# A change to a kernel

A Trainium2 kernel in Tile for eight cores. Each change is traced through the code before it is run; then its result is given, and at the end why.

## The inputs

From the reference program:

~~~python
D_MODEL = 1024
BATCH = 1
SEQ = 512
DEPTH = 2
DN_HEADS = 4
DN_HEAD_DIM = 128
DN_WIDTH = DN_HEADS * DN_HEAD_DIM
DN_CONV = 4
DN_CHUNK = 64
SWA_HEADS = 8
SWA_HEAD_DIM = 64
SWA_WIDTH = SWA_HEADS * SWA_HEAD_DIM
DILATED_CONFIGS = ((128, 1), (512, 4), (2048, 16))
ATTN_BLOCK = 128
ROPE_THETA = 500000.0
ROPE_DIM = SWA_HEAD_DIM // 4
D_MIX = DN_WIDTH + SWA_WIDTH
IN_SPLITS = (3 * DN_WIDTH, DN_WIDTH, DN_HEADS, DN_HEADS, SWA_WIDTH, SWA_WIDTH, SWA_WIDTH)
IN_WIDTH = sum(IN_SPLITS)
D_FF = 2816
FFN_CONV = 3
NORM_EPS = 1e-6
kernel_name = "hymba_style_deltanet_dilated_swa_convglu"
_drawn_inputs = setup_float32
def setup_float32(seed: int = 0) -> dict:
    key = jax.random.key(0)
    ks = jax.random.split(key, 16)
    f32 = jnp.float32
    def normal(k, shape, scale):
        return jax.random.normal(k, shape, f32) * scale
    def gain(k, shape):
        return 1.0 + 0.02 * jax.random.normal(k, shape, f32)
    x = normal(ks[0], (BATCH, SEQ, D_MODEL), 1.0)
    pre_mix_norm = gain(ks[1], (DEPTH, D_MODEL))
    w_in = normal(ks[2], (DEPTH, D_MODEL, IN_WIDTH), D_MODEL ** -0.5)
    dn_conv = normal(ks[3], (DEPTH, DN_CONV, 3 * DN_WIDTH), DN_CONV ** -0.5)
    dn_a_log = jnp.log(jax.random.uniform(ks[4], (DEPTH, DN_HEADS), f32, 1.0, 16.0))
    dt = jnp.exp(jax.random.uniform(ks[5], (DEPTH, DN_HEADS), f32, math.log(1e-3), math.log(1e-1)))
    dn_dt_bias = dt + jnp.log(-jnp.expm1(-dt))
    dn_out_norm = gain(ks[6], (DEPTH, DN_HEAD_DIM))
    w_out = normal(ks[7], (DEPTH, D_MIX, D_MODEL), D_MIX ** -0.5)
    post_mix_norm = gain(ks[8], (DEPTH, D_MODEL))
    pre_ffn_norm = gain(ks[9], (DEPTH, D_MODEL))
    ffn_up = normal(ks[10], (DEPTH, D_MODEL, 2 * D_FF), D_MODEL ** -0.5)
    ffn_conv = normal(ks[11], (DEPTH, FFN_CONV, 2 * D_FF), FFN_CONV ** -0.5)
    ffn_conv_bias = normal(ks[12], (DEPTH, 2 * D_FF), 0.02)
    ffn_down = normal(ks[13], (DEPTH, D_FF, D_MODEL), D_FF ** -0.5)
    post_ffn_norm = gain(ks[14], (DEPTH, D_MODEL))
    return {"x": x, "pre_mix_norm": pre_mix_norm, "w_in": w_in, "dn_conv": dn_conv,
            "dn_a_log": dn_a_log, "dn_dt_bias": dn_dt_bias, "dn_out_norm": dn_out_norm,
            "w_out": w_out, "post_mix_norm": post_mix_norm, "pre_ffn_norm": pre_ffn_norm,
            "ffn_up": ffn_up, "ffn_conv": ffn_conv, "ffn_conv_bias": ffn_conv_bias,
            "ffn_down": ffn_down, "post_ffn_norm": post_ffn_norm}
def setup_float32(seed=0):
    import zlib
    import numpy as np
    out = dict(_drawn_inputs(seed))
    spreads = {}
    factors = {'post_ffn_norm': 3.162}
    for name, (base, spread) in spreads.items():
        noise = np.random.default_rng([zlib.crc32(name.encode()), seed]).standard_normal(out[name].shape)
        drawn = base * np.exp(spread * noise) if base else spread * noise
        out[name] = __import__('jax').numpy.asarray(drawn.astype(out[name].dtype))
    for name, factor in factors.items():
        out[name] = (out[name] * factor).astype(out[name].dtype)
    return out
def setup_inputs():
    return {k: jnp.asarray(v).astype(jnp.bfloat16) for k, v in setup_float32(0).items()}
~~~

## The kernel

This version passes the check below. Parts that the changes do not touch are left out, as marked.

~~~python
import numpy as np
import ml_dtypes
import concourse.bass as bass
from concourse import mybir
BF = mybir.dt.bfloat16
F32 = mybir.dt.float32
ALU = mybir.AluOpType
ACT = mybir.ActivationFunctionType
# ... lines 9 to 15 stand in the diff
def input_shard_spec():
    return {"x": (None, MESH, None), "ffn_down": (None, MESH, None)}
def _consts():
    i = np.arange(128)
    ident = np.eye(128)
# ... lines 21 to 24 left out
    incl_t = (i[:, None] <= i[None, :]).astype(np.float32)
# ... lines 26 to 32 left out
    pos = np.arange(512, dtype=np.float64)
# ... lines 34 to 46 left out
    mult = ((d >= 0) & (d <= 128)).astype(int) + ((d >= 0) & (d % 4 == 0)) + ((d >= 0) & (d % 16 == 0))
    bias = np.where(mult > 0, 8.0 * np.log(np.maximum(mult, 1)), -240000.0)
# ... lines 49 to 52 left out
    return tobf(ident), tobf(c1), tobf(c2), f32(c3), f32(cf)
def kernel(tc, ins, outs):
    nc = tc.nc
    c0n, c1n, c2n, c3n, cfn = _consts()
    pools = [tc.sbuf_pool(name="cst", bufs=1), tc.sbuf_pool(name="wk", bufs=1), tc.sbuf_pool(name="sm", bufs=1),
             tc.psum_pool(name="ps", bufs=2)]
    cst, wkp, smp, psp = [p.__enter__() for p in pools]
# ... lines 60 to 66 stand in the diff
            tag = tag or alias.get(name, name)
            return wkp.tile(shape, dt, name=name, tag=tag, bufs=4 if tag in ("ge", "cv") else 2 if tag in two else 1)
    def sm(w, name, dt=F32):
        return smp.tile([128, w], dt, name=name, tag=name, bufs=1)
    def ps(tag, shape, dt=F32, name="ps"):
        return psp.tile(shape, dt, name=name, tag=tag)
    def bc(ap, shape):
        return ap.to_broadcast(shape)
    def dep(inst, on):
        tc.add_manual_dep(inst.ins, on.ins.name, mybir.DependencyInfo(mybir.DependencyClass.Sync, mybir.DependencyReason.DATA), reason="load pacing")
        return inst
    V, T, G = nc.vector, nc.tensor, nc.gpsimd
# ... lines 79 to 89 left out
    A.dma_start = staticmethod(nc.scalar.dma_start)
    def nosync(inst, names):
        for n in names:
            tc.add_manual_dep(inst.ins, n, mybir.DependencyInfo(mybir.DependencyClass.NoSync, mybir.DependencyReason.DATA), reason="table order")
# ... lines 94 to 100 left out
    if True:
        man = manual()
        A.preload_act_table_set(NLE)
# ... lines 104 to 109 stand in the diff
        norms = ("pre_mix_norm", "post_mix_norm", "pre_ffn_norm", "post_ffn_norm")
        def load_norm(n):
            A.dma_start(out=nrm_n[16 * n:16 * n + 16, :], in_=ins[norms[n]].rearrange("l (k p) -> (l k) p", p=128))
# ... lines 113 to 115 left out
        ident = c0[:]
        pid = nc.sync.partition_id()
        h = nc.sync.snap(pid // 2)
        h128 = nc.sync.snap(h * 128)
# ... lines 120 to 127 stand in the diff
            w = w_in[l]
            src = win[l].rearrange("(k p) c -> p k c", p=128)
            def seg(off, width, dcol, stride=None):
                if stride:
                    i = nc.sync.dma_start(out=w[:, :, dcol:dcol + 2 * width], in_=src[:, :, bass.ds(off, stride + 1)][:, :, 0:stride + 1:stride])
                else:
                    i = nc.sync.dma_start(out=w[:, :, dcol:dcol + width], in_=src[:, :, bass.ds(off, width)])
                if on is not None:
                    dep(i, on)
            if part != 1:
                seg(h128 + 512, 128, KK)
                seg(h + 2048, 1, KBA)
                seg(h + 2052, 1, KBA + 1)
                seg(p64 + 3080, 64, KBV)
            if part != 0:
                seg(p64 + 2056, 64, KBQ)
                seg(p64 + 2568, 64, KBK)
                if l == 0:
# ... lines 146 to 163 stand in the diff
        c1 = cst.tile(list(c1n.shape), BF, name="c1")
        c2 = cst.tile(list(c2n.shape), BF, name="c2")
        cf = cst.tile(list(cfn.shape), F32, name="cf")
        triu, mgt = cf[:, 0:128], cf[:, 128:256]
        perm = c1[:, 0:128]
        incl_t = c1[:, 128:256]
        strict = c1[:, 256:384]
        negmt = [c1[:, 384 + 128 * j:512 + 128 * j] for j in range(len(LEVELS))]
        cosT, sinT = c2[:, 0:512], c2[:, 512:1024]
        c3 = cst.tile(list(c3n.shape), F32, name="c3")
        w_out = [cst.tile([128, 8, 1024], BF, name=f"w_out{l}") for l in range(2)]
# ... lines 175 to 183 stand in the diff
                dep(nc.sync.dma_start(out=w_up[l][:, :, g, :], in_=src[:, :, bass.ds(pf352 + g * DFF, FL)]), on)
            dep(nc.sync.dma_start(out=w_dn[l][:, 0:2, :], in_=ins["ffn_down"][l, 0:256, :].rearrange("(k p) m -> p k m", p=128)), on)
            dep(nc.sync.dma_start(out=w_dn[l][0:96, 2, :], in_=ins["ffn_down"][l, 256:352, :]), on)
        def const(val, dt, name, w=128):
            t = cst.tile([128, w], dt, name=name)
            V.memset(t[:], val)
            return t
        ones_d = const(1.0 / 1024, BF, "ones_d")
# ... lines 192 to 204 stand in the diff
            t = cst.tile([128, rows], F32, name=name)
            V.tensor_copy(t[0:width, :], p[0:width, :])
            return t
        def norm_w(n, l):
            return nrm[:, 16 * n + 8 * l:16 * n + 8 * l + 8]
        def rms_rstd(src):
            sq = wk.tile([128, 8, 64], BF, "sq")
            A.activation(sq[:], src, ACT.Square)
            p = ps("g", [128, 64])
            for k in range(8):
                T.matmul(p[:], lhsT=ones_d[:], rhs=sq[:, k, :], start=(k == 0), stop=(k == 7))
            r = wk.tile([128, 64], F32, "rstd")
            A.activation(r[:], p[:], ACT.Ln, bias=eps6[:])
# ... lines 218 to 228 stand in the diff
                T.matmul(p[:], lhsT=ident, rhs=warm_src[:], start=True, stop=True)
        def send(xw, r, tag, nwarm):
            hT = []
            for q in range(4):
                ho = wk.tile([128, 2, 64], BF, f"ho{q}")
                lasth = V.tensor_tensor(ho[:], xw[:, 2 * q:2 * q + 2, :], bc(r[:].unsqueeze(1), [128, 2, 64]), ALU.mult)
                hT.append(gather(ho[:], tag, q))
# ... lines 236 to 238 left out
        class Rms:
# ... lines 240 to 244 left out
            def add(self, q):
# ... lines 246 to 252 left out
        class PostNorm:
            def __init__(self, yps, w):
                self.y, self.w, self.rms = yps, w, Rms()
                self.yw = wk.tile([128, 8, 64], F32, "yw")
# ... lines 257 to 259 left out
            def finish(self, xT, wpre, tag, nwarm):
                r = self.rms.rstd()
                warm(nwarm)
                yr = wk.tile([128, 8, 64], F32, "yw")
# ... lines 264 to 275 left out
                xw = wk.tile([128, 8, 64], F32, "xw")
                V.tensor_tensor(xw[:], xn[:], bc(wpre.unsqueeze(2), [128, 8, 64]), ALU.mult)
                r2 = rms2.rstd()
                hT, _ = send(xw, r2, tag, 9)
                return xn, hT
        px = ps("X", [128, 8, 64], BF)
# ... lines 282 to 285 left out
        xw = wk.tile([128, 8, 64], F32, "xw")
        V.tensor_tensor(xw[:], px[:], bc(norm_w(0, 0).unsqueeze(2), [128, 8, 64]), ALU.mult)
        V.tensor_copy(xT[:], px[:])
        hT, lasth = send(xw, rms_rstd(px[:]), "m0", 8)
        load_win(0, 1, lasth)
        fb_n = cst.tile([16, 384], BF, name="fb_n")
        V.memset(fb_n[:], 0.0)
        fcv = ins["ffn_conv"].rearrange("l j c -> (l j) c")
        fbi = ins["ffn_conv_bias"]
        nc.sync.dma_start(out=fb_n[0:6, 0:FL], in_=fcv[:, bass.ds(pf352, FL)])
        nc.sync.dma_start(out=fb_n[6:12, 0:FL], in_=fcv[:, bass.ds(pf352 + DFF, FL)])
        nc.sync.dma_start(out=fb_n[12:14, 0:FL], in_=fbi[:, bass.ds(pf352, FL)])
# ... lines 298 to 305 stand in the diff
        V.tensor_scalar(negea[:], negea[:], -1.0, None, ALU.mult)
        V.tensor_copy(dtb[:], ab[:, 1, :])
        dcd = {}
        def build_dcd(l):
            for s in (1, 0, 2):
                d = cst.tile([128, 4, 128], BF, name=f"dcd{l}{s}")
# ... lines 312 to 317 left out
        def build_fcd(l):
            for g in range(2):
                d = cst.tile([128, 3, 128], BF, name=f"fcd{l}{g}")
                for j in range(3):
                    c = g * 6 + l * 3 + j
                    V.tensor_scalar(d[0:96, j, 0:96], ident[0:96, 0:96], fbp[2][0:96, c:c + 1], None, ALU.mult)
                fcd[l, g] = d
# ... lines 325 to 334 stand in the diff
                for k in ks:
# ... lines 336 to 354 stand in the diff
            pre1 = A.preload_act_table_set(EXPT)
            done(man)
            iss = tc.issue_after(pre1.ins)
# ... lines 358 to 556 stand in the diff
            T.matmul(prot[:], lhsT=perm, rhs=bqk[:], start=True, stop=True)
            rc = wk.tile([128, 512], BF, "rc")
            nosync(V.tensor_tensor(rc[:], bqk[:], cosT, ALU.mult), [hold])
            rs = wk.tile([128, 512], BF, "rs")
            V.tensor_tensor(rs[:], prot[:], sinT, ALU.mult)
            qr = wk.tile([64, 512], BF, "qr")
# ... lines 563 to 569 stand in the diff
                n = 128 * (t + 1)
                pss = ps("g", [128, 512], name="pss")
                T.matmul(pss[:, 0:n], lhsT=qr[:, 128 * t:128 * t + 128], rhs=kr[:, 0:n], start=True, stop=True)
                Sb = wk.tile([128, 512], F32, "Sb")
                mx = sm(1, f"mx{t}")
                V.tensor_tensor_reduce(Sb[:, 0:n], pss[:, 0:n], c3[:, offs[t]:offs[t] + n], 1.0, -1e30, ALU.add, ALU.max, mx[:])
# ... lines 576 to 582 left out
            def at_b(t):
                n = 128 * (t + 1)
                pPT = ps("g", [128, 512], BF, name="pPT")
                for kb in range(t + 1):
                    T.transpose(pPT[:, 128 * kb:128 * kb + 128], Pn[t][:, 128 * kb:128 * kb + 128], ident)
                PT = wk.tile([128, 512], BF, "PT")
# ... lines 589 to 629 stand in the diff
            pn.rms.add(3)
            xT, hF = pn.finish(xT, norm_w(2, l), f"f{l}", 5)
            A.preload_act_table_set(GELU)
            if l == 0:
                fbp.extend(param_t(fb_n[:, 128 * i:128 * i + 128], 16, 128, f"fbp{i}") for i in range(3))
# ... lines 635 to 638 left out
            def upm(i, gg, ks):
                if ks[0] == 0:
# ... lines 641 to 647 stand in the diff
            def tap(i, gg, j):
                return fbp[i][0:fw[i], gg * 6 + l * 3 + j:gg * 6 + l * 3 + j + 1]
            def uconv_a(i, gg):
                w = fw[i]
                cv = wk.tile([128, 512], F32, "cv")
                A.activation(cv[0:w, :], pu[i, gg][0:w, :], ACT.Identity, bias=fbp[i][0:w, 12 + 2 * gg + l:13 + 2 * gg + l], scale=tap(i, gg, 2))
                cvo[i, gg] = cv
            def uconv_v(i, gg):
                w, p, cv = fw[i], pu[i, gg], cvo[i, gg]
# ... lines 657 to 664 left out
            def uconv_pe(i, gg):
                up = xps["kq"[gg]]
                A.copy(up[0:fw[i], 3:515], pu[i, gg][0:fw[i], :])
                return up
            def uconv_mm(i, gg, up):
                w = fw[i]
                pc = ps("V", [128, 512], name="pcv")
# ... lines 672 to 720 left out
            at = wk.tile([128, 512], BF, "act2")
# ... lines 722 to 726 left out
            py2 = [ps("X", [128, 2, 64], name="py2") for i in range(4)]
            pn = PostNorm(py2, norm_w(3, l))
            drs = []
            def rsum(mp):
# ... lines 731 to 737 stand in the diff
                    cp("AV"[mi], ds[:, :, mi, :], pds[m][:].rearrange("p (s t) -> p s t", s=8))
                dr = cst.tile([128, 8, 128], BF, name=f"drcv{mp}_{l}", tag=f"drcv{mp}")
                with tc.collective(replica_groups=G8, shared_outs=[dr[:]], sems=1, stream=f"rs{l}{mp}") as cc:
                    inc = cc.remote_dma_broadcast_einops(dr[:], ds[:].rearrange("p s m t -> p s (m t)"), remote_sem=cc.sems[0],
                                                         rearrange="R p S f -> S p R f")
                    cc.wait_inc(cc.sems[0], inc, acquire=[dr[:]])
# ... lines 744 to 756 left out
            xT, hT = pn.finish(xT, norm_w(0, 1), "m1" if l == 0 else None, 5)
# ... lines 758 to 765 left out
        with tc.collective(replica_groups=G8, shared_outs=[fin[:]], sems=1, stream="fin") as cc:
            inc = cc.remote_dma_broadcast_einops(fin[:], fo[:], remote_sem=cc.sems[0], repeat="R p f -> S p R f")
            cc.wait_inc(cc.sems[0], inc, acquire=[fin[:]])
# ... lines 769 to 772 left out
~~~

## The check

Each version is built for the chip and then run in the instruction-level simulator with its race detector on. The run must end, and the outputs must be finite and agree with the reference within bounds. A version can fail by a data race, a semaphore race, a deadlock, NaN or inf, wrong values, a read of memory that it has not written, or a refusal by the build. The simulator fills memory that was never written with NaN and refuses most reads of bytes that still belong to an earlier tile. Tile gives a tile its slot at its first write; tiles of one tag take their slots in the order in which the code first writes them, while other ready work may be reordered; a deadlock over slots is found when the kernel is built.

## Change 1, to the kernel above

~~~diff
--- before.py
+++ after.py
@@ -9,7 +9,8 @@
 G8 = [list(range(8))]
 EPS = 1e-6
 MESH = ("core_a", "core_b", "hbm")
-KQ, KK, KV, KZ, KBQ, KBK, KBV, KBA, WC = 0, 128, 256, 384, 448, 512, 576, 640, 642
+KQ, KK, KV, KZ, KBQ, KBK, KBV, KBA, WC = 0, 128, 256, 384, 512, 576, 640, 704, 706
+TW = 259
 DFF = 2816
 FL = 352
 LEVELS = [1, 2, 4, 8, 16, 32, 64]
@@ -60,7 +61,7 @@
     E = mybir.EngineType
     two = {"xT", "S", "P", "PT", "up", "Sb", "yw", "cv"}
     two |= {f"{n}{g}" for n in "XU" for g in range(2)}
-    alias = {"ktok": "k2", "qt0": "lm0", "xw": "yw", "th": "cv", "ro": "yw", "og": "yw", "act0": "gtD", "act1": "vb", "act2": "nek", "xp_q": "up", "xp_k": "up", "xp_v": "up"}
+    alias = {"ktok": "k2", "qt0": "lm0", "xw": "yw", "th": "cv", "ro": "yw", "og": "yw", }
     class wk:
         @staticmethod
         def tile(shape, dt, name, tag=None):
@@ -104,6 +105,7 @@
         x_own = cst.tile([64, 1024], BF, name="x_own")
         nc.sync.dma_start(out=x_own[:], in_=ins["x"][0])
         c0d, c1d, c2d, c3d, cfd = (nc.inline_tensor(a, name=n) for a, n in ((c0n, "c0"), (c1n, "c1"), (c2n, "c2"), (c3n, "c3"), (cfn, "cf")))
+        csd = nc.inline_tensor(np.concatenate([np.zeros((1, 128)), np.ones((1, 128))]).astype(np.float32), name="cs")
         c0 = cst.tile(list(c0n.shape), BF, name="c0")
         A.dma_start(out=c0[:], in_=c0d[:, :])
         nrm_n = cst.tile([64, 128], BF, name="nrm_n")
@@ -120,8 +122,14 @@
         p64 = nc.sync.snap(pid * 64)
         pf352 = nc.sync.snap(pid * FL)
         half = nc.sync.snap(pid % 2)
-        oth = nc.sync.snap(h128 + (half * -64 + 64))
-        hf = nc.sync.snap(half * 64)
+        pe_pid = nc.tensor.partition_id()
+        pe_win = nc.tensor.snap(pe_pid % 2 * 256 + 1)
+        pe_own = nc.tensor.snap(pe_pid // 4)
+        pe_st = nc.tensor.snap(pe_pid // 2 * 2)
+        v_pid = nc.vector.partition_id()
+        v_half2 = nc.vector.snap(v_pid % 2 * 2)
+        v_half4 = nc.vector.snap(v_pid % 2 * 4)
+        a_half64 = nc.scalar.snap(nc.scalar.partition_id() % 2 * 64)
         win = ins["w_in"]
         w_in = [cst.tile([128, 8, WC], BF, name=f"w_in{l}") for l in range(2)]
         def load_win(l, part, on=None):
@@ -146,18 +154,18 @@
                     dep(nc.sync.dma_start(out=cf[:], in_=cfd[:, :]), on)
                     dep(nc.sync.dma_start(out=c1[:], in_=c1d[:, :]), on)
                 seg(h128, 128, KQ)
-                seg(p64 + 1024, 64, KV)
-                seg(oth + 1024, 64, KV + 64)
-                seg(p64 + 1536, 64, KZ)
+                seg(h128 + 1024, 128, KV)
+                seg(h128 + 1536, 128, KZ)
         load_win(0, 0)
         cv_n = cst.tile([8, 3, 128], BF, name="cv_n")
         dcv = ins["dn_conv"].rearrange("l j c -> (l j) c")
         nc.sync.dma_start(out=cv_n[:, 0, :], in_=dcv[:, bass.ds(h128, 128)])
         nc.sync.dma_start(out=cv_n[:, 1, :], in_=dcv[:, bass.ds(h128 + 512, 128)])
-        nc.sync.dma_start(out=cv_n[:, 2, 0:64], in_=dcv[:, bass.ds(p64 + 1024, 64)])
-        nc.sync.dma_start(out=cv_n[:, 2, 64:128], in_=dcv[:, bass.ds(oth + 1024, 64)])
-        on_n = cst.tile([2, 64], BF, name="on_n")
-        nc.sync.dma_start(out=on_n[:], in_=ins["dn_out_norm"][:, bass.ds(hf, 64)])
+        nc.sync.dma_start(out=cv_n[:, 2, :], in_=dcv[:, bass.ds(h128 + 1024, 128)])
+        on_n = cst.tile([2, 128], BF, name="on_n")
+        nc.sync.dma_start(out=on_n[:], in_=ins["dn_out_norm"][:, :])
+        hmask = cst.tile([128, 1], F32, name="hmask")
+        nc.sync.dma_start(out=hmask[:], in_=csd[bass.ds(half, 1), :].rearrange("o p -> p o"))
         ab = cst.tile([128, 2, 2], BF, name="ab")
         for j, nm in enumerate(("dn_a_log", "dn_dt_bias")):
             nc.sync.dma_start(out=ab[:, j, :], in_=ins[nm][:, bass.ds(h, 1)].rearrange("l o -> o l").partition_broadcast(128))
@@ -175,9 +183,7 @@
         w_up = [cst.tile([128, 8, 2, FL], BF, name=f"w_up{l}") for l in range(2)]
         w_dn = [cst.tile([128, 3, 1024], BF, name=f"w_dn{l}") for l in range(2)]
         def load_out(l, on):
-            for hh in range(2):
-                dep(nc.sync.dma_start(out=w_out[l][64 * hh:64 * hh + 64, :, :],
-                                      in_=ins["w_out"][l, 512 * hh:512 * hh + 512, :].rearrange("(r p) m -> p r m", p=64)), on)
+            dep(nc.sync.dma_start(out=w_out[l][:], in_=ins["w_out"][l].rearrange("(r p) m -> p r m", p=128)), on)
         def load_ffn(l, on):
             src = ins["ffn_up"][l].rearrange("(k p) c -> p k c", p=128)
             for g in range(2):
@@ -192,13 +198,19 @@
         ones_1 = const(1.0, BF, "ones_1")
         ones_h = const(1.0 / 128, BF, "ones_h")
         ones_f = const(1.0, F32, "ones_f")
-        xps = {n: cst.tile([128, 515], BF, name="xp" + n) for n in "kqv"}
-        for n in "kqv":
+        xps = {n: cst.tile([128, 515], BF, name="xp" + n) for n in "kq"}
+        for n in "kq":
             V.memset(xps[n][:, 0:3], 0.0)
+        hTs = [cst.tile([128, 2, 516], BF, name=f"hT{q}") for q in range(4)]
+        for q in range(4):
+            V.memset(hTs[q][:, :, 0:4], 0.0)
+        msgd = const(0.0, BF, "msgd", 512)
+        vtok = cst.tile([128, 4, 128], BF, name="vtok")
+        V.memset(vtok[:], 0.0)
         warm_src = const(0.0, BF, "warm_src", 512)
         eps6 = const(EPS, F32, "eps6", 1)
         epsq = const(128 * EPS * EPS, F32, "epsq", 1)
-        halfp = const(0.5, F32, "halfp", 4)
+        halfp = const(0.5, F32, "halfp", 2)
         def param_t(src, rows, width, name):
             p = ps("g", [128, rows], BF, name="pt")
             T.transpose(p[0:width, :], src, ident[0:rows, 0:rows])
@@ -218,11 +230,11 @@
             A.activation(r[:], r[:], ACT.Exp, scale=-0.5)
             return r
         def gather(ho, tag, q):
-            ev = cst.tile([128, 2, 8, 64], BF, name=f"hT{tag}{q}", tag=f"hT{q}")
-            with tc.collective(replica_groups=G8, shared_outs=[ev[:]], sems=1, stream=f"ag{tag}{q}") as cc:
-                inc = cc.remote_dma_broadcast_einops(ev[:], ho, remote_sem=cc.sems[0], repeat="R p k t -> S p k R t")
-                cc.wait_inc(cc.sems[0], inc, acquire=[ev[:]])
-            return ev
+            ev = hTs[q][:, :, 4:516].rearrange("p k (r t) -> p k r t", r=8)
+            with tc.collective(replica_groups=G8, shared_outs=[ev], sems=1, stream=f"ag{tag}{q}") as cc:
+                inc = cc.remote_dma_broadcast_einops(ev, ho, remote_sem=cc.sems[0], repeat="R p k t -> S p k R t")
+                cc.wait_inc(cc.sems[0], inc, acquire=[ev])
+            return hTs[q]
         def warm(n):
             p = ps("g", [128, 512], name="warm")
             for i in range(n):
@@ -298,8 +310,8 @@
         nc.sync.dma_start(out=fb_n[14:16, 0:FL], in_=fbi[:, bass.ds(pf352 + DFF, FL)])
         dep(nc.sync.dma_start(out=c2[:], in_=c2d[:, :]), lasth)
         cvp = [param_t(cv_n[:, s, :], 8, 128, f"cvp{s}") for s in range(3)]
-        onp = param_t(on_n[:], 2, 64, "onp")
-        V.tensor_scalar(onp[0:64, :], onp[0:64, :], 0.5, None, ALU.mult)
+        onp = param_t(on_n[:], 2, 128, "onp")
+        V.tensor_scalar(onp[:], onp[:], 0.5, None, ALU.mult)
         negea = cst.tile([128, 2], F32, name="negea")
         dtb = cst.tile([128, 2], F32, name="dtb")
         A.activation(negea[:], ab[:, 0, :], ACT.Exp)
@@ -325,10 +337,15 @@
         for l in range(2):
             W = w_in[l]
             def h_(k, lo=0, n=512):
-                return hT[k // 2][:].rearrange("p k r t -> p k (r t)")[:, k % 2, lo:lo + n]
-            def proj(pp, c, wd, ks):
+                return hT[k // 2][:, k % 2, 4 + lo:4 + lo + n]
+            def hw_(k):
+                return hT[k // 2][:, k % 2, bass.ds(pe_win, TW)]
+            def projb(pp, ks):
                 for k in ks:
-                    i = T.matmul(pp[0:wd, :], lhsT=W[:, k, c:c + wd], rhs=h_(k), start=(k == 0), stop=(k == 7))
+                    T.matmul(pp[:], lhsT=W[:, k, KBQ:KBQ + 128], rhs=h_(k), start=(k == 0), stop=(k == 7))
+            def proj(pp, c, ks):
+                for k in ks:
+                    i = T.matmul(pp[:], lhsT=W[:, k, c:c + 128], rhs=hw_(k), start=(k == 0), stop=(k == 7))
                 return i
             pt = ps("V", [128, 4, 66], name="ptok")
             def projt(ks):
@@ -336,19 +353,21 @@
                     for t in range(4):
                         T.matmul(pt[:, t, :], lhsT=h_(k, 128 * t, 128), rhs=W[:, k, KBV:KBV + 66],
                                  start=(k == 0 and t == 0), stop=(k == 7), skip_group_check=True)
-            pk = ps("X", [128, 512], name="pk")
+            pk = ps("X", [128, TW], name="pk")
             for q_ in range(4):
                 projt(range(2 * q_, 2 * q_ + 2))
-                first = proj(pk, KK, 128, range(2 * q_, 2 * q_ + 2))
+                first = proj(pk, KK, range(2 * q_, 2 * q_ + 2))
             if l == 0:
                 dep(nc.sync.dma_start(out=c3[:], in_=c3d[:, :]), first)
                 load_out(0, first)
                 load_ffn(0, first)
                 load_win(1, 2, first)
                 load_out(1, first)
-            ad = sm(4, "ad")
-            V.tensor_scalar(ad[:], pt[:, :, 65], dtb[:, l:l + 1], None, ALU.add)
-            aa = sm(4, "aa")
+            ba = smp.tile([128, 2, 2], F32, name="ba", tag="ba", bufs=1)
+            V.tensor_copy(ba[:], pt[:, bass.ds(v_half2, 2), 64:66])
+            ad = sm(2, "ad")
+            V.tensor_scalar(ad[:], ba[:, :, 1], dtb[:, l:l + 1], None, ALU.add)
+            aa = sm(2, "aa")
             V.scalar_tensor_tensor(aa[:], ad[:], -1.0, ad[:], ALU.mult, ALU.min)
             A.activation(aa[:], aa[:], ACT.Exp)
             A.activation(aa[:], aa[:], ACT.Ln, bias=1.0)
@@ -358,199 +377,133 @@
             iss.__enter__()
             A.log.clear()
             def cp(eng, out, src):
-                (A.copy if eng == "A" else V.tensor_copy)(out, src)
+                return (A.copy if eng == "A" else V.tensor_copy)(out, src)
             def conv(xp, s, tag):
-                pc = ps(tag, [128, 512], name="pc")
+                pc = ps(tag, [128, 256], name="pc")
                 for j in range(4):
-                    T.matmul(pc[:], lhsT=dcd[l, s][:, j, :], rhs=xp[:, j:j + 512], start=(j == 0), stop=(j == 3))
+                    T.matmul(pc[:], lhsT=dcd[l, s][:, j, :], rhs=xp[:, j:j + 256], start=(j == 0), stop=(j == 3))
                 return pc
             def silu(pc, n):
-                th = wk.tile([128, 512], F32, "th")
+                th = wk.tile([128, 256], F32, "th")
                 A.activation(th[:], pc[:], ACT.Tanh)
-                a = wk.tile([128, 512], BF, "silu_" + n)
+                a = wk.tile([128, 256], BF, "silu_" + n)
                 V.scalar_tensor_tensor(a[:], th[:], 1.0, pc[:], ALU.add, ALU.mult)
                 return a
-            V.tensor_copy(xps["k"][:, 3:515], pk[:])
-            g = sm(4, "g")
+            xk = wk.tile([128, TW], BF, "xk")
+            V.tensor_copy(xk[:], pk[:])
+            g = sm(2, "g")
             V.scalar_tensor_tensor(g[:], ad[:], 0.0, aa[:], ALU.max, ALU.add)
             V.tensor_scalar(g[:], g[:], negea[:, l:l + 1], None, ALU.mult)
-            am = wk.tile([128, 4, 128], F32, "am")
-            for c in range(4):
+            am = wk.tile([128, 2, 128], F32, "am")
+            for c in range(2):
                 V.tensor_scalar(am[:, c, :], strict, g[:, c:c + 1], None, ALU.mult)
-            beta = sm(4, "beta")
-            A.activation(beta[:], pt[:, :, 64], ACT.Tanh, scale=0.5)
-            pck = conv(xps["k"], 1, "f")
+            beta = sm(2, "beta")
+            A.activation(beta[:], ba[:, :, 0], ACT.Tanh, scale=0.5)
+            pck = conv(xk, 1, "f")
             ka = silu(pck, "k")
-            k2 = wk.tile([128, 512], BF, "k2")
+            k2 = wk.tile([128, 256], BF, "k2")
             V.tensor_tensor(k2[:], ka[:], ka[:], ALU.mult)
             V.tensor_scalar(beta[:], beta[:], 0.5, 0.5, ALU.mult, ALU.add)
-            vtok = wk.tile([128, 4, 64], BF, "vtok")
-            pgt = ps("g", [128, 4, 128], name="pgt")
-            for c in range(4):
+            pgt = ps("g", [128, 2, 128], name="pgt")
+            for c in range(2):
                 T.matmul(pgt[:, c, :], lhsT=am[:, c, :], rhs=triu, start=True, stop=True)
-            pg = ps("V", [128, 16], name="pg")
+            pg = ps("V", [128, 6], name="pg")
             for n, m in enumerate((triu, mgt, ones_f[:])):
-                T.matmul(pg[:, 4 * n:4 * n + 4], lhsT=m, rhs=g[:], start=True, stop=True)
-            pb = ps("X", [128, 512], name="pb")
-            proj(pb, KBQ, 128, range(8))
-            gt = wk.tile([128, 4, 128], BF, "gt")
+                T.matmul(pg[:, 2 * n:2 * n + 2], lhsT=m, rhs=g[:], start=True, stop=True)
+            gt = wk.tile([128, 2, 128], BF, "gt")
             gti = A.activation(gt[:], pgt[:], ACT.Exp)
-            nosync(A.copy(vtok[:], pt[:, :, 0:64]), [gti.ins.name])
-            eg = sm(12, "eg")
-            A.activation(eg[:], pg[:, 0:12], ACT.Exp)
-            eG, eD, dc = eg[:, 0:4], eg[:, 4:8], eg[:, 8:12]
-            pkk = ps("g", [128, 4, 128], name="pkk")
-            for c in range(4):
+            nosync(A.copy(vtok[:, :, bass.ds(a_half64, 64)], pt[:, :, 0:64]), [gti.ins.name])
+            eg = sm(6, "eg")
+            A.activation(eg[:], pg[:], ACT.Exp)
+            eG, eD, dc = eg[:, 0:2], eg[:, 2:4], eg[:, 4:6]
+            pkk = ps("g", [128, 2, 128], name="pkk")
+            for c in range(2):
                 T.matmul(pkk[:, c, :], lhsT=ka[:, 128 * c:128 * c + 128], rhs=ka[:, 128 * c:128 * c + 128], start=True, stop=True)
-            pssq = ps("V", [128, 4], name="pssq")
-            for c in range(4):
+            pssq = ps("V", [128, 2], name="pssq")
+            for c in range(2):
                 T.matmul(pssq[:, c:c + 1], lhsT=k2[:, 128 * c:128 * c + 128], rhs=ones_1[:, 0:1], start=True, stop=True)
-            sse = sm(4, "sse")
+            sse = sm(2, "sse")
             V.tensor_scalar(sse[:], pssq[:], EPS, None, ALU.add)
-            Dm = sm(4, "Dm")
+            Dm = sm(2, "Dm")
             V.reciprocal(Dm[:], sse[:])
             V.tensor_tensor(Dm[:], Dm[:], beta[:], ALU.mult)
-            LT = wk.tile([128, 4, 128], BF, "LT")
-            for c in range(4):
+            LT = wk.tile([128, 2, 128], BF, "LT")
+            for c in range(2):
                 V.scalar_tensor_tensor(LT[:, c, :], pkk[:, c, :], Dm[:, c:c + 1], gt[:, c, :], ALU.mult, ALU.mult)
             lm = []
             for j in range(len(LEVELS)):
-                m = wk.tile([128, 4, 128], BF, f"lm{j}")
-                lmi = (V if j < 2 else G).tensor_tensor(m[:], LT[:], bc(negmt[j].unsqueeze(1), [128, 4, 128]), ALU.mult)
+                m = wk.tile([128, 2, 128], BF, f"lm{j}")
+                lmi = (V if j < 2 else G).tensor_tensor(m[:], LT[:], bc(negmt[j].unsqueeze(1), [128, 2, 128]), ALU.mult)
                 lm.append(m)
                 if j == 1:
                     hold = lmi.ins.name
-            rinv = sm(4, "rinv")
+            rinv = sm(2, "rinv")
             G.tensor_tensor(rinv[:], sse[:], halfp[:], ALU.pow)
-            gtm = wk.tile([128, 4, 128], BF, "gtm")
-            G.tensor_tensor(gtm[:], gt[:], bc(incl_t.unsqueeze(1), [128, 4, 128]), ALU.mult)
-            DeD = sm(4, "DeD")
+            gtm = wk.tile([128, 2, 128], BF, "gtm")
+            G.tensor_tensor(gtm[:], gt[:], bc(incl_t.unsqueeze(1), [128, 2, 128]), ALU.mult)
+            DeD = sm(2, "DeD")
             V.tensor_tensor(DeD[:], Dm[:], eD, ALU.mult)
-            negG = sm(4, "negG")
+            negG = sm(2, "negG")
             V.tensor_scalar(negG[:], eG, -1.0, None, ALU.mult)
-            pXU = [ps("X", [128, 2, 2, 128], name=f"pXU{g_}") for g_ in range(2)]
+            pXU = [ps("X", [128, 2, 128], name=f"pXU{c}") for c in range(2)]
             X, U = [None, None], [None, None]
             mmx = dict(stop=True, skip_group_check=True)
-            def evac(g_, last):
-                X[g_] = wk.tile([128, 2, 128], BF, f"X{g_}")
-                cp("AV"[g_], X[g_][:], pXU[g_][:, 0])
+            def evac(c, last):
+                X[c] = wk.tile([128, 128], BF, f"X{c}")
+                cp("AV"[c], X[c][:], pXU[c][:, 0])
                 if not last:
-                    U[g_] = wk.tile([128, 2, 128], BF, f"U{g_}")
-                    cp("VA"[g_], U[g_][:], pXU[g_][:, 1])
-            for g_ in range(2):
-                for cc_ in range(2):
-                    c = 2 * g_ + cc_
-                    T.matmul(pXU[g_][:, 0, cc_, :], lhsT=ident, rhs=ident, start=(cc_ == 0), **mmx)
-                    T.matmul(pXU[g_][:, 1, cc_, :], lhsT=ident, rhs=ident, start=False, **mmx)
-                    T.matmul(pXU[g_][:, 0, cc_, :], lhsT=lm[0][:, c, :], rhs=ident, start=False, **mmx)
-                    T.matmul(pXU[g_][:, 1, cc_, :], lhsT=ident, rhs=lm[0][:, c, :], start=False, **mmx)
-                evac(g_, False)
+                    U[c] = wk.tile([128, 128], BF, f"U{c}")
+                    cp("AV"[c], U[c][:], pXU[c][:, 1])
+            for c in range(2):
+                T.matmul(pXU[c][:, 0, :], lhsT=ident, rhs=ident, start=True, **mmx)
+                T.matmul(pXU[c][:, 1, :], lhsT=ident, rhs=ident, start=False, **mmx)
+                T.matmul(pXU[c][:, 0, :], lhsT=lm[0][:, c, :], rhs=ident, start=False, **mmx)
+                T.matmul(pXU[c][:, 1, :], lhsT=ident, rhs=lm[0][:, c, :], start=False, **mmx)
+                evac(c, False)
             for j in range(1, len(LEVELS)):
                 last = j == len(LEVELS) - 1
                 ws = []
-                for g_ in range(2):
-                    pv = ps("V", [128, 2, 128], name="pv")
-                    for cc_ in range(2):
-                        T.matmul(pv[:, cc_, :], lhsT=lm[j][:, 2 * g_ + cc_, :], rhs=X[g_][:, cc_, :], start=(cc_ == 0), **mmx)
-                    w = wk.tile([128, 2, 128], BF, f"W{g_}")
-                    cp("AV"[g_], w[:], pv[:])
+                for c in range(2):
+                    pv = ps("V", [128, 128], name="pv")
+                    T.matmul(pv[:], lhsT=lm[j][:, c, :], rhs=X[c][:], start=True, stop=True)
+                    w = wk.tile([128, 128], BF, f"W{c}")
+                    cp("AV"[c], w[:], pv[:])
                     ws.append(w)
-                for g_ in range(2):
-                    w = ws[g_]
-                    for cc_ in range(2):
-                        T.matmul(pXU[g_][:, 0, cc_, :], lhsT=U[g_][:, cc_, :], rhs=w[:, cc_, :], start=False, **mmx)
+                for c in range(2):
+                    T.matmul(pXU[c][:, 0, :], lhsT=U[c][:], rhs=ws[c][:], start=False, **mmx)
                     if not last:
-                        for cc_ in range(2):
-                            T.matmul(pXU[g_][:, 1, cc_, :], lhsT=w[:, cc_, :], rhs=U[g_][:, cc_, :], start=False, **mmx)
-                    evac(g_, last)
+                        T.matmul(pXU[c][:, 1, :], lhsT=ws[c][:], rhs=U[c][:], start=False, **mmx)
+                    evac(c, last)
+            pb = ps("f", [128, 512], name="pb")
+            projb(pb, range(8))
             act_out = {"k": ka}
             def branch(n, c, s):
-                p = ps("f", [128, 512], name="p" + n)
-                proj(p, c, 128, range(8))
-                i = (V.tensor_copy if n == "q" else A.copy)(xps[n][:, 3:515], p[:])
+                p = ps("f", [128, TW], name="p" + n)
+                proj(p, c, range(8))
+                xp = wk.tile([128, TW], BF, "x" + n)
+                i = cp("V" if n == "q" else "A", xp[:], p[:])
                 if n == "q":
                     nosync(i, [hold])
-                act_out[n] = silu(conv(xps[n], s, "f"), n)
+                act_out[n] = silu(conv(xp, s, "f"), n)
             branch("q", KQ, 0)
             def tr(a, tag):
-                p = ps(tag, [128, 4, 128], BF, name="ptr")
-                for c in range(4):
+                p = ps(tag, [128, 2, 128], BF, name="ptr")
+                for c in range(2):
                     T.transpose(p[:, c, :], a[:, 128 * c:128 * c + 128], ident)
                 return p
-            R = wk.tile([128, 4, 256], BF, "R")
+            R = wk.tile([128, 2, 256], BF, "R")
             qa = act_out["q"]
             ptk = tr(ka, "f")
-            ktok = wk.tile([128, 4, 128], BF, "ktok")
+            ktok = wk.tile([128, 2, 128], BF, "ktok")
             A.copy(ktok[:], ptk[:])
-            nek = wk.tile([128, 4, 128], BF, "nek")
-            G.tensor_tensor(R[:, :, 0:128], ktok[:], bc(DeD[:].unsqueeze(2), [128, 4, 128]), ALU.mult)
-            G.tensor_tensor(nek[:], ktok[:], bc(negG[:].unsqueeze(2), [128, 4, 128]), ALU.mult)
-            pqk = ps("f", [128, 4, 128], name="pqk")
-            for c in range(4):
+            nek = wk.tile([128, 2, 128], BF, "nek")
+            G.tensor_tensor(R[:, :, 0:128], ktok[:], bc(DeD[:].unsqueeze(2), [128, 2, 128]), ALU.mult)
+            G.tensor_tensor(nek[:], ktok[:], bc(negG[:].unsqueeze(2), [128, 2, 128]), ALU.mult)
+            pqk = ps("f", [128, 2, 128], name="pqk")
+            for c in range(2):
                 T.matmul(pqk[:, c, :], lhsT=ka[:, 128 * c:128 * c + 128], rhs=qa[:, 128 * c:128 * c + 128], start=True, stop=True)
-            for c in range(4):
+            for c in range(2):
                 V.scalar_tensor_tensor(R[:, c, 128:256], pqk[:, c, :], Dm[:, c:c + 1], gtm[:, c, :], ALU.mult, ALU.mult)
-            zs = wk.tile([64, 512], BF, "zs")
-            pz_ = ps("f", [128, 512], name="pz_")
-            proj(pz_, KZ, 64, range(8))
-            thz = wk.tile([128, 512], F32, "th")
-            A.activation(thz[0:64, :], pz_[0:64, :], ACT.Tanh, scale=0.5)
-            V.scalar_tensor_tensor(zs[:], thz[0:64, :], 1.0, pz_[0:64, :], ALU.add, ALU.mult)
-            branch("v", KV, 2)
-            va = act_out["v"]
-            ptv = tr(va, "f")
-            vb = wk.tile([128, 4, 128], BF, "vb")
-            V.tensor_tensor(vb[:], ptv[:], bc(rinv[:].unsqueeze(2), [128, 4, 128]), ALU.mult)
-            ptq = tr(qa, "f")
-            qtok = wk.tile([128, 4, 128], BF, "qtok")
-            qt0 = wk.tile([128, 4, 128], BF, "qt0")
-            A.copy(qt0[:], ptq[:])
-            G.tensor_tensor(qtok[:], qt0[:], bc(eG.unsqueeze(2), [128, 4, 128]), ALU.mult)
-            q2 = wk.tile([128, 512], BF, "q2")
-            A.activation(q2[:], qa[:], ACT.Square, scale=float(np.sqrt(128 * EPS)))
-            ZY = wk.tile([128, 4, 256], BF, "ZY")
-            AQ = wk.tile([128, 4, 256], BF, "AQ")
-            pzs = []
-            for c2_ in range(2):
-                pz = ps("V", [128, 2, 256], name="pz")
-                for cc_ in range(2):
-                    c = 2 * c2_ + cc_
-                    T.matmul(pz[:, cc_, :], lhsT=X[c2_][:, cc_, :], rhs=R[:, c, :], start=True, stop=True)
-                cp("AV"[c2_], ZY[:, 2 * c2_:2 * c2_ + 2, :], pz[:])
-            for c2_ in range(2):
-                pa = ps("X", [128, 2, 256], name="pa")
-                for cc_ in range(2):
-                    c = 2 * c2_ + cc_
-                    T.matmul(pa[:, cc_, 128:256], lhsT=qtok[:, c, :], rhs=ident, start=(cc_ == 0), stop=False, skip_group_check=True)
-                for cc_ in range(2):
-                    c = 2 * c2_ + cc_
-                    T.matmul(pa[:, cc_, :], lhsT=nek[:, c, :], rhs=ZY[:, c, :], start=False, stop=True, skip_group_check=True)
-                cp("AV"[c2_], AQ[:, 2 * c2_:2 * c2_ + 2, :], pa[:])
-            po = [ps("V", [128, 256], name=f"po{i}") for i in range(2)]
-            S = None
-            for c in range(4):
-                if c < 3:
-                    pS = ps("f", [128, 128], name="pS")
-                    T.matmul(pS[:], lhsT=ZY[:, c, 0:128], rhs=vb[:, c, :], start=True, stop=(c == 0))
-                    if c:
-                        T.matmul(pS[:], lhsT=AQ[:, c, 0:128], rhs=S[:], start=False, stop=True)
-                    Sn = wk.tile([128, 128], BF, "S")
-                    if c:
-                        V.scalar_tensor_tensor(Sn[:], S[:], dc[:, c:c + 1], pS[:], ALU.mult, ALU.add)
-                    else:
-                        V.tensor_copy(Sn[:], pS[:])
-                oc = po[c // 2][:, 128 * (c % 2):128 * (c % 2) + 128]
-                T.matmul(oc, lhsT=vb[:, c, :], rhs=ZY[:, c, 128:256], start=(c % 2 == 0), stop=(c == 0), skip_group_check=True)
-                if c:
-                    T.matmul(oc, lhsT=S[:], rhs=AQ[:, c, 128:256], start=False, stop=True, skip_group_check=True)
-                if c < 3:
-                    S = Sn
-            o2 = wk.tile([128, 512], BF, "o2")
-            og = wk.tile([64, 512], F32, "og")
-            hs = [slice(0, 256), slice(256, 512)]
-            for i, e in enumerate(hs):
-                A.activation(o2[:, e], po[i][:], ACT.Square)
-                V.scalar_tensor_tensor(og[:, e], po[i][0:64, :], onp[0:64, l:l + 1], zs[:, e], ALU.mult, ALU.mult)
             bqk = wk.tile([128, 512], BF, "bqk")
             nosync(A.copy(bqk[:], pb[:]), [gti.ins.name])
             prot = ps("g", [128, 512], name="prot")
@@ -563,7 +516,7 @@
             kr = wk.tile([64, 512], BF, "kr")
             V.tensor_tensor(qr[:], rc[0:64, :], rs[0:64, :], ALU.add)
             V.tensor_tensor(kr[:], rc[64:128, :], rs[64:128, :], ALU.add)
-            msg = wk.tile([128, 512], BF, "msg")
+            msga = wk.tile([128, 512], BF, "msga")
             offs = [0, 128, 384, 768]
             Pn = [None] * 4
             def at_a(t):
@@ -589,41 +542,114 @@
                 A.copy(PT[:, 0:n], pPT[:, 0:n])
                 pob = ps("g", [128, 128], name="pob")
                 for kb in range(t + 1):
-                    T.matmul(pob[64:128, :], lhsT=vtok[:, kb, :], rhs=PT[:, 128 * kb:128 * kb + 128],
+                    T.matmul(pob[:], lhsT=vtok[:, kb, :], rhs=PT[:, 128 * kb:128 * kb + 128],
                              start=(kb == 0), stop=(kb == t))
-                A.copy(msg[64:128, 128 * t:128 * t + 128], pob[64:128, :])
+                A.copy(msga[:, 128 * t:128 * t + 128], pob[:])
             at_a(0)
             at_a(1)
             at_b(0)
+            branch("v", KV, 2)
+            va = act_out["v"]
+            ptv = tr(va, "f")
+            vb = wk.tile([128, 2, 128], BF, "vb")
+            V.tensor_tensor(vb[:], ptv[:], bc(rinv[:].unsqueeze(2), [128, 2, 128]), ALU.mult)
+            ptq = tr(qa, "f")
+            qtok = wk.tile([128, 2, 128], BF, "qtok")
+            qt0 = wk.tile([128, 2, 128], BF, "qt0")
+            A.copy(qt0[:], ptq[:])
+            G.tensor_tensor(qtok[:], qt0[:], bc(eG.unsqueeze(2), [128, 2, 128]), ALU.mult)
+            q2 = wk.tile([128, 256], BF, "q2")
+            A.activation(q2[:], qa[:], ACT.Square, scale=float(np.sqrt(128 * EPS)))
             at_a(2)
             at_b(1)
+            zs = wk.tile([128, 256], BF, "zs")
+            pz_ = ps("f", [128, TW], name="pz_")
+            proj(pz_, KZ, range(8))
+            thz = wk.tile([128, 256], F32, "th")
+            A.activation(thz[:], pz_[:, 3:TW], ACT.Tanh, scale=0.5)
+            V.scalar_tensor_tensor(zs[:], thz[:], 1.0, pz_[:, 3:TW], ALU.add, ALU.mult)
             at_a(3)
             at_b(2)
             at_b(3)
+            def exch(src, name):
+                mx_all = cst.tile([128, 8, 64], BF, name=f"{name}{l}", tag=name)
+                with tc.collective(replica_groups=G8, shared_outs=[mx_all[:]], sems=1, stream=f"{name}{l}") as cc:
+                    inc = cc.remote_dma_broadcast_einops(mx_all[:], src.rearrange("p (s t) -> p s t", s=8), remote_sem=cc.sems[0],
+                                                         rearrange="R p S t -> S p R t")
+                    cc.wait_inc(cc.sems[0], inc, acquire=[mx_all[:]])
+                return mx_all
+            mx_a = exch(msga[:], "mxa")
+            ZY = wk.tile([128, 2, 256], BF, "ZY")
+            for c in range(2):
+                pz = ps("V", [128, 256], name="pz")
+                T.matmul(pz[:], lhsT=X[c][:], rhs=R[:, c, :], start=True, stop=True)
+                cp("AV"[c], ZY[:, c, :], pz[:])
+            pB = ps("V", [128, 128], name="pB")
+            T.matmul(pB[:], lhsT=ZY[:, 0, 0:128], rhs=vb[:, 0, :], start=True, stop=True)
+            S1 = wk.tile([128, 128], BF, "S1")
+            A.copy(S1[:], pB[:])
+            paA = ps("X", [128, 256], name="paA")
+            T.matmul(paA[:, 128:256], lhsT=qtok[:, 1, :], rhs=ident, start=True, stop=False, skip_group_check=True)
+            T.matmul(paA[:], lhsT=nek[:, 1, :], rhs=ZY[:, 1, :], start=False, stop=True, skip_group_check=True)
+            AQ1 = wk.tile([128, 256], BF, "AQ1")
+            V.tensor_copy(AQ1[:], paA[:])
+            pS = ps("V", [128, 128], name="pS")
+            T.matmul(pS[:], lhsT=ZY[:, 1, 0:128], rhs=vb[:, 1, :], start=True, stop=False)
+            T.matmul(pS[:], lhsT=AQ1[:, 0:128], rhs=S1[:], start=False, stop=True)
+            S2 = wk.tile([128, 128], BF, "S2")
+            V.scalar_tensor_tensor(S2[:], S1[:], dc[:, 1:2], pS[:], ALU.mult, ALU.add)
+            stf = cst.tile([128, 8, 128], BF, name=f"stf{l}", tag="stf")
+            with tc.collective(replica_groups=G8, shared_outs=[stf[:]], sems=1, stream=f"stf{l}") as cc:
+                inc = cc.remote_dma_broadcast_einops(stf[:], S2[:], remote_sem=cc.sems[0], repeat="R p f -> S p R f")
+                cc.wait_inc(cc.sems[0], inc, acquire=[stf[:]])
+            paB = ps("X", [128, 256], name="paB")
+            T.matmul(paB[:, 0:128], lhsT=qtok[:, 0, :], rhs=ident, start=True, stop=False, skip_group_check=True)
+            T.matmul(paB[:, 0:128], lhsT=nek[:, 0, :], rhs=ZY[:, 0, 128:256], start=False, stop=True, skip_group_check=True)
+            T.matmul(paB[:, 128:256], lhsT=ZY[:, 0, 0:128], rhs=nek[:, 0, :], start=False, stop=True, skip_group_check=True)
+            M0 = wk.tile([128, 128], BF, "M0")
+            V.scalar_tensor_tensor(M0[:], ident, dc[:, 0:1], paB[:, 128:256], ALU.mult, ALU.add)
+            Gm = wk.tile([128, 256], BF, "Gm")
+            V.tensor_scalar(Gm[:, 0:128], paB[:, 0:128], hmask[:], None, ALU.mult)
+            pG = ps("f", [128, 128], name="pG")
+            T.matmul(pG[:], lhsT=M0[:], rhs=AQ1[:, 128:256], start=True, stop=True)
+            V.tensor_scalar(Gm[:, 128:256], pG[:], hmask[:], None, ALU.mult)
+            po = ps("V", [128, 256], name="po")
+            for c in range(2):
+                T.matmul(po[:, 128 * c:128 * c + 128], lhsT=vb[:, c, :], rhs=ZY[:, c, 128:256], start=(c == 0), stop=False, skip_group_check=True)
+            T.matmul(po[:, 128:256], lhsT=S1[:], rhs=AQ1[:, 128:256], start=False, stop=False, skip_group_check=True)
             iss.__exit__(None, None, None)
             names = list(A.log)
             man = manual()
             nosync(A.preload_act_table_set(NLE), names)
-            pos_ = [ps("f", [128, 256], name="pos") for i in range(2)]
-            ro = wk.tile([64, 512], F32, "ro")
-            for i, e in enumerate(hs):
-                T.matmul(pos_[i][:], lhsT=ones_1[:], rhs=q2[:, e], start=True, stop=False)
-                T.matmul(pos_[i][:], lhsT=ones_h[:], rhs=o2[:, e], start=False, stop=True)
-                A.activation(ro[:, e], pos_[i][0:64, :], ACT.Ln, bias=epsq[0:64, :])
-                A.activation(ro[:, e], ro[:, e], ACT.Exp, scale=-0.5)
-                V.tensor_tensor(msg[0:64, e], og[:, e], ro[:, e], ALU.mult)
-            mx_all = cst.tile([128, 8, 64], BF, name=f"mixr{l}", tag="mixr")
-            with tc.collective(replica_groups=G8, shared_outs=[mx_all[:]], sems=1, stream=f"mx{l}") as cc:
-                inc = cc.remote_dma_broadcast_einops(mx_all[:], msg[:].rearrange("p (s t) -> p s t", s=8), remote_sem=cc.sems[0],
-                                                     rearrange="R p S t -> S p R t")
-                cc.wait_inc(cc.sems[0], inc, acquire=[mx_all[:]])
-            warm(6)
-            py = [ps("XXVV"[i], [128, 2, 64], name="py") for i in range(4)]
+            mxp = wk.tile([128, 4, 64], BF, "mxp")
+            mxv = mx_a[:].rearrange("p (j s) t -> p j s t", s=2)
+            V.tensor_tensor(mxp[:], mxv[:, :, 0, :], mxv[:, :, 1, :], ALU.add)
+            T.matmul(po[:], lhsT=stf[:, bass.ds(pe_st, 1), :], rhs=Gm[:], start=False, stop=True, skip_group_check=True)
+            o2 = wk.tile([128, 256], BF, "o2")
+            og = wk.tile([128, 256], F32, "og")
+            ro = wk.tile([128, 256], F32, "ro")
+            A.activation(o2[:], po[:], ACT.Square)
+            V.scalar_tensor_tensor(og[:], po[:], onp[:, l:l + 1], zs[:], ALU.mult, ALU.mult)
+            pos = ps("f", [128, 256], name="pos")
+            T.matmul(pos[:], lhsT=ones_1[:], rhs=q2[:], start=True, stop=False)
+            T.matmul(pos[:], lhsT=ones_h[:], rhs=o2[:], start=False, stop=True)
+            A.activation(ro[:], pos[:], ACT.Ln, bias=epsq[:])
+            A.activation(ro[:], ro[:], ACT.Exp, scale=-0.5)
+            V.tensor_tensor(msgd[:].rearrange("p (s f) -> p s f", f=64)[:, bass.ds(v_half4, 4), :], og[:].rearrange("p (s f) -> p s f", f=64),
+                            ro[:].rearrange("p (s f) -> p s f", f=64), ALU.mult)
+            mx_d = exch(msgd[:], "mxd")
+            py = [ps("XXgg"[i], [128, 2, 64], name="py") for i in range(4)]
+            for m in range(8):
+                for j in range(4):
+                    T.matmul(py[m // 2][:, m % 2, :], lhsT=w_out[l][:, 4 + j, 128 * m:128 * m + 128], rhs=mxp[:, j, :],
+                             start=(m % 2 == 0 and j == 0), stop=False, skip_group_check=True)
+            warm(3)
             pn = PostNorm(py, norm_w(1, l))
             for q in range(4):
                 for m in (2 * q, 2 * q + 1):
-                    for r in range(8):
-                        T.matmul(py[q][:, m % 2, :], lhsT=w_out[l][:, r, 128 * m:128 * m + 128], rhs=mx_all[:, r, :], start=(r == 0), stop=(r == 7))
+                    for r in range(4):
+                        T.matmul(py[q][:, m % 2, :], lhsT=w_out[l][:, r, 128 * m:128 * m + 128],
+                                 rhs=mx_d[:].rearrange("p (h s) t -> p h s t", s=2)[:, r, bass.ds(pe_own, 1), :], start=False, stop=(r == 3), skip_group_check=True)
                 pn.piece(q)
                 if q:
                     pn.rms.add(q - 1)
@@ -641,7 +667,7 @@
                     pu[i, gg] = ps("Xf"[gg], [128, 512], name="pu")
                 for k in ks:
                     r_ = T.matmul(pu[i, gg][0:fw[i], :], lhsT=w_up[l][:, k, gg, 128 * i:128 * i + fw[i]],
-                                  rhs=hF[k // 2][:].rearrange("p k r t -> p k (r t)")[:, k % 2, :],
+                                  rhs=hF[k // 2][:, k % 2, 4:516],
                                   start=(k == 0), stop=(k == 7))
                 return r_
             cvo, acts = {}, {}
@@ -731,7 +757,7 @@
                 for r in range(8):
                     T.matmul(py2[mp][:].rearrange("p m t -> p (m t)"), lhsT=ident, rhs=drs[mp][:, r, :], start=(r == 0), stop=(r == 7))
             for mp in range(4):
-                ds = wk.tile([128, 8, 2, 64], BF, f"dsnd{mp}", tag=("R", "ZY", "AQ", "Sb")[mp])
+                ds = wk.tile([128, 8, 2, 64], BF, f"dsnd{mp}", tag=("dsnd0", "dsnd1", "dsnd2", "Sb")[mp])
                 for mi in range(2):
                     m = 2 * mp + mi
                     dmm(m, [2] if m < 6 else [0, 1, 2])
~~~

### Trace

1. Hunks in order.
- Constants: KZ widens to 128 columns; KBQ..WC shift; TW = 259.
- alias: `act0..2` get own tags; the `xp_*` entries go.
- `csd` inline table; per-engine registers on PE, Vector and Scalar.
- Loads: KV, KZ, `cv_n`, `on_n` whole head; `hmask`; `w_out` as 8 rows of 128.
- Persistent `hTs` (516 columns), `msgd`, `vtok`; `halfp` width 2; `onp` 128 rows.
- `gather` writes into `hTs`.
- Delta net: two chunks of 128 tokens per core instead of four; PSUM tags X, V, f, g re-dealt; `pb` moves from X to f.
- Attention: `vtok` 128 wide, `msga`; collectives `mxa`, `stf`, `mxd`.
- State hand-over through `stf`, `Gm`, `M0`; `py` on "XXgg"; `warm(3)` after the first `py` matmuls.
- FFN reads `4:516`; `dsnd0..2` own tags.

2. Columns of `w_in`. KQ 0, KK 128, KV 256, KZ 384..511, KBQ 512, KBK 576, KBV 640, KBA 704, 705; WC = 706. `KBV:KBV + 66` is 640..705, and `KBQ:KBQ + 128` covers KBQ and KBK. Every segment is written: `seg(h128 + 1536, 128, KZ)` fills all 128.

3. Token window. Is it in bounds? `pe_pid % 2 * 256 + 1` is 1 or 257. From 1, columns 1..259 hold tokens -3..255; from 257, columns 257..515 hold tokens 253..511, the last of 516. Columns 1..3 are not filled by any collective: `V.memset(hTs[q][:, :, 0:4], 0.0)` writes them. The convolution reads `xp[:, j:j + 256]`, at most 258 of 259. In bounds.

4. Reuse of `hTs`. Formerly each gather made a fresh tile of one slot; now one tile is rewritten. Could a peer write while this core still reads? `shared_outs=[ev]` and `acquire=[ev]` name the same bytes, and the earlier matmul reads are accesses to that tile, so the readiness is ordered behind them. `hF` is sent after every layer reader of `hT`, and `m1` after every `hF` reader, by data.

5. Registers. `pe_*` occur only in matmul operands, `v_*` only in V operations, `a_half64` only in `A.copy`, `half` and `h` only in sync DMAs. No engine uses another's register. The offsets are in the free dimension, so the partition rule is not involved.

6. Gates. `pt[:, bass.ds(v_half2, 2), 64:66]` takes chunks 0,1 or 2,3. `g`, `ad`, `aa`, `beta`, `sse`, `halfp` are all two wide. `pg` is 6 columns: `2 * n:2 * n + 2`, n = 0..2, split as eG, eD, dc. `dc[:, 0:1]` and `dc[:, 1:2]` exist.

7. Inversion. `pXU[c]` is 256 fp32, one bank. Only the first matmul has `start=True`. The Trainium skill (PSUM page) says this clears the bits of the whole bank, so the next `start=False` onto block 1 overwrites and later ones add. j = 1, 3, 6: `pv`, `W{c}`, then `pXU`; at j = 6 only X is taken. `X0/X1/U0/U1` keep two slots by `two`. `pv` cycles two V slots, after `pt`, `pg` and `pssq` are read.

8. State algebra. The old recurrence was S' = dc·S + AQkᵀS + B, and output SᵀAQq. With S0 unknown, `S1` = B0, and chunk 1 needs T0ᵀ·AQ1q, with T0 = dc0·I + (nekᵀZYk)ᵀ. The transpose is ZYkᵀ·nek, exactly `T.matmul(paB[:, 128:256], lhsT=ZY[:, 0, 0:128], rhs=nek[:, 0, :]`. `M0` is T0, and as lhsT it gives T0ᵀAQ1. The first half of `Gm` is AQ0q. `lhsT=stf[:, bass.ds(pe_st, 1), :]` is `S2` of the even core of the pair, S0 for the odd one (index at most 6). Even cores multiply by `hmask` 0, odd by 1: row `half` of `csd`. Even cores' `S2` is the state after chunk 1, `dc1·S1 + pS`. The values agree.

9. Accumulation bits. `paB`: `start=True` on 0:128, then an add, then an overwrite at 128:256 where bits are clear. `paA`: 128:256 started, then 0:256, adding right and overwriting left. `po`: c = 0 starts, c = 1 overwrites its clear columns, `S1` and `stf` add. No second start falls in the bank. Closed.

10. Attention message. Is the other half of `vtok` unwritten? `V.memset(vtok[:], 0.0)` covers it and only `bass.ds(a_half64, 64)` is replaced. So `pob` has the head at rows 0:64 or 64:128 and zeros elsewhere; rank 2j plus rank 2j+1 gives the 128 rows of `w_out` block 4 + j. `mxp` is [128, 4, 64]; correct.

11. Delta message. `msgd` has 8 blocks of 64; `bass.ds(v_half4, 4)` writes blocks 0..3 or 4..7. Receiver S gets block S from rank 2r + S//4: `[:, r, bass.ds(pe_own, 1), :]`, `pe_own` = pid // 4. `w_out` block r is head r. The remaining half is zero and unread by the matmul. Correct.

12. Operand legality. Each V instruction has at most one PSUM input: `M0` (ident, paB), `og` (po, zs), `zs` (thz, pz_), `S2` (S1, pS). Gpsimd operands `sse`, `halfp`, `gt`, `ktok`, `qt0` are SBUF. The size-1 middle dimensions of the `stf` and `mx_d` slices leave 128 and 64 elements per partition; a builder objection to rank is not shown.

13. Slots of f: pck, pb, pq, its conv, ptk, pqk, v, its conv, ptv, ptq, pz_, pG, pos. `pb` holds one slot until the `bqk` copy, which waits only on `gti`; the others pass through the second slot, each read before the next. V: pz, pz, pB, pS, po; py no longer needs V. X: pXU0, pXU1, paA, paB, py0, py1, in order of release.

14. Slots of g. `py[2]` and `py[3]` take both, then `warm(3)` needs a third before the `mx_d` matmuls. Does this lock? The warm-up must follow the release of `py[2]`, which needs its `r` matmuls and `pn.piece(2)`. Those need `mx_d`, not the warm-up, and are other ready work that may go ahead. A sum in `Rms.add`, if also in g, would wait likewise. A cycle would need a piece that depends on an earlier `add`, for instance through one shared square buffer; the bodies of `Rms` and `piece` are left out, so this stays open. From the printed lines there is no cycle.

15. Table loads. `mxa` and `stf` now lie inside `issue_after(pre1.ins)`; ready signals are exempt from its edges, so peers are not held. The NLE load waits on `names`, the logged ACT Exp and Tanh work; none needs anything after it. `o2`'s Square moves behind it, but `rms_rstd` uses Square beside Ln and Exp.

16. yw tag: `og`, `ro`, then `PostNorm.yw`; two slots, the first freed by the `msgd` product. Correct order.

17. Space. Added: `w_in` 2048, `stf` 2048, `mx` 1024, `msgd` 1024, `vtok` 1024, dsnd 6144, act 2048 and about 3.9 KiB of small tiles. Halving lm, X, U, R, ZY, AQ, gt, silu and the rest, and dropping `xpv`, returns about as much. Growth is small; the total cannot be formed.

18. Weighing. No certain fault is found. The riskiest new access is the tag-g warm-up behind `py[2]`, closed as far as printed by the independence of the `mx_d` matmuls from it; next is the dynamic window, closed by the memset of columns 0:4. A pass is forecast, with a build deadlock over g as the main alternative.

Verdict before the run: it passes the check (chance of passing: 70 in 100).

### Result

The version deadlocked.

~~~text
concourse.bass_interp.DeadlockException: Deadlock detected!
Tile warm_868 (needed by I-869, InstMatmult from kernel.py::241) is waiting for a slot of tag 'g' of pool 'ps' (bufs=2); all of that tag's slots are held by py_834, py_835.
If the tiles on a line above must be live at the same time, raise bufs= for their tag or give some of them another tag.
Core 0, ins I-870, InstMatmult from kernel.py::241 deadlocked waiting for instruction I-869, InstMatmult from kernel.py::241 to start in instruction I-870
Core 0, ins I-871, InstMatmult from kernel.py::241 deadlocked waiting for instruction I-870, InstMatmult from kernel.py::241 to start in instruction I-871
Core 0, ins I-875, InstMatmult from kernel.py::651 deadlocked waiting for instruction I-871, InstMatmult from kernel.py::241 to start in instruction I-875
Core 0, ins I-876, InstMatmult from kernel.py::651 deadlocked waiting for instruction I-875, InstMatmult from kernel.py::651 to start in instruction I-876
Core 0, ins I-877, InstMatmult from kernel.py::651 deadlocked waiting for instruction I-876, InstMatmult from kernel.py::651 to start in instruction I-877
Core 0, ins I-881, InstMatmult from kernel.py::651 deadlocked waiting for instruction I-878, InstMatmult from kernels/tile_own_4
~~~

## Trying a fix

`py_834` and `py_835` are `py[2]` and `py[3]`: the change's "XXgg" deals them both slots of tag g, and the `mxp` matmuls write them with the sums left open. `warm(3)` then asks g for a third tile, `warm_868`, for its matmuls I-869 to I-871. I-875, an `mx_d` matmul, waits for I-871 on the tensor queue. Only the `mx_d` matmuls close the sums that `pn.piece` reads, so no g slot is released. Step 14 saw the shortage but let the `mx_d` matmuls pass the warm-up; the message shows them behind it. The repair must leave g free for short tiles: later warm-ups, and likely the sums of `Rms`, need it too, so moving `warm(3)` alone would not do. Tag V has both slots by then: `S2` has read `pS`, and `o2` and `og` have read `po`.

~~~diff
--- before.py
+++ after.py
@@ -639,5 +639,5 @@
                             ro[:].rearrange("p (s f) -> p s f", f=64), ALU.mult)
             mx_d = exch(msgd[:], "mxd")
-            py = [ps("XXgg"[i], [128, 2, 64], name="py") for i in range(4)]
+            py = [ps("XXVV"[i], [128, 2, 64], name="py") for i in range(4)]
             for m in range(8):
                 for j in range(4):
~~~

With "XXVV" the four sums hold X and V, so the warm-up takes a free g slot and the `mx_d` matmuls follow. The new wait is for `po`, whose `stf` matmul and both readers stand before the first `py` matmul, so no cycle forms. PSUM keeps its four tags of two banks, and SBUF is unchanged. What remains is a fault that the deadlock hid, in the exchanges, the reused `hTs` or the left-out norm code. A pass is more likely than not. Chance of passing: 77 in 100.

The patched version passed the check.

The run confirms the cure: the deadlock is gone and no second fault showed, though the patched version was not run on a chip. "so moving `warm(3)` alone would not do" is unproven: the later warm-ups in `finish` stand after all four `pn.piece` calls, and the `Rms` sums are a guess at left-out lines. The rest of the change stays; `py[3]` now also waits for `og` and `o2` to read `po`. No other printed place shows the slip.

## Why change 1 failed

What decides is order on one engine: here a matmul that waited for a slot held back the matmuls written after it, even those that needed none of its data. The message's chain of matmuls, each waiting for the one before to start, shows it. Before the change `warm(6)` stood ahead of `py`, and `py` lay in "XXVV", so a warm-up found g free of long-lived sums.

On a chip. The build stops while the instructions are being ordered, so no program exists and nothing reaches a chip.

The trace in hindsight. Step 14 found the place and asked the right question, then closed it falsely: the last matmuls "are other ready work that may go ahead". Whether they pass an earlier matmul that waits for a slot was assumed. The lock needed no shared buffer in the left-out bodies of `Rms` and `piece`, the route that step 14 left open.

Step 13's note that "py no longer needs V" was true, and step 14 rightly counted both g slots as taken. Step 18 repeated the false part when it called the warm-up "closed as far as printed by the independence of the `mx_d` matmuls from it": data independence did not let those matmuls pass.

Step 17 formed no total of the space, and the result does not turn on it: the patched version keeps all those sizes and passes.

To carry over. When a change gives long-lived accumulators all the slots of a PSUM tag, list every later tile of that tag asked for before the accumulators' last uses, warm-up tiles included. Inside a manual schedule that lists their engine, do not count on the matmuls written after a matmul that waits for a slot to pass it, even where no data ties them.
